# A change to a kernel

A Trainium2 kernel in raw Bass. Each change is traced through the code before it is run; then its result is given, and at the end why.

## The inputs

From the reference program:

~~~python
D_MODEL = 1024
BATCH = 1
SEQ = 256
DEPTH = 2
CONV_WIDTH = 512
CONV_K = 3
SSM_WIDTH = 512
SSM_GROUP = 16
SSM_GROUPS = SSM_WIDTH // SSM_GROUP
SSM_STATE = 64
DT_MIN = 0.001
DT_MAX = 0.1
ATTN_HEADS = 8
HEAD_DIM = 64
ATTN_WIDTH = ATTN_HEADS * HEAD_DIM
IDX_HEADS = 4
IDX_DIM = 64
TOPK_MAX = 256
Q_BLOCK = 128
ROPE_THETA = 10000.0
N_BRANCH = 3
D_FF_DENSE = 2816
N_EXPERTS = 8
TOP_K_EXPERTS = 2
D_FF_EXPERT = 3584
N_DENSE_LAYERS = (DEPTH + 1) // 2
N_MOE_LAYERS = DEPTH // 2
EPS = 1e-6
IN_SIZES = (CONV_WIDTH, CONV_WIDTH, CONV_WIDTH, SSM_WIDTH, ATTN_WIDTH, HEAD_DIM, HEAD_DIM,
            IDX_HEADS * IDX_DIM, IDX_DIM, IDX_HEADS, N_BRANCH * D_MODEL)
IN_COLS = sum(IN_SIZES)
kernel_name = "hybrid_conv_s5_dsa_moe_block"
~~~

The reference program's inputs, by name, type and shape:

~~~text
x: float32 [1, 256, 1024]
ln1_g: float32 [2, 1024]
w_in: float32 [2, 1024, 6084]
conv_w: float32 [2, 3, 512]
ssm_lam_re: float32 [2, 32, 64]
ssm_lam_im: float32 [2, 32, 64]
ssm_log_dt: float32 [2, 32]
ssm_b_re: float32 [2, 32, 64, 16]
ssm_b_im: float32 [2, 32, 64, 16]
ssm_c_re: float32 [2, 32, 16, 64]
ssm_c_im: float32 [2, 32, 16, 64]
ssm_d: float32 [2, 512]
ssm_w_glu: float32 [2, 512, 512]
q_norm_g: float32 [2, 64]
k_norm_g: float32 [2, 64]
w_out_a: float32 [2, 512, 1024]
w_out_b: float32 [2, 512, 1024]
w_out_c: float32 [2, 512, 1024]
w_o: float32 [2, 1024, 1024]
ln2_g: float32 [2, 1024]
ffn_w1: float32 [1, 1024, 2816]
ffn_w3: float32 [1, 1024, 2816]
ffn_w2: float32 [1, 2816, 1024]
router_w: float32 [1, 1024, 8]
moe_w1: float32 [1, 8, 1024, 3584]
moe_w3: float32 [1, 8, 1024, 3584]
moe_w2: float32 [1, 8, 3584, 1024]
~~~

## The kernel

This version passes the check below. Parts that the changes do not touch are left out, as marked.

~~~python
from contextlib import ExitStack
import numpy as np
import concourse.bass as bass
from concourse import mybir
ALU = mybir.AluOpType
ACT = mybir.ActivationFunctionType
F32 = mybir.dt.float32
F32R = mybir.dt.float32r
I32 = mybir.dt.int32
AX_X = mybir.AxisListType.X
P = 128
D = 1024
SEQ = 256
BLOCKS = SEQ // P
DEPTH = 2
KD = D // P
# ... lines 17 to 19 left out
GROUP = 16
STATE = 64
SCHUNKS = (SSM // GROUP) * STATE // P
HEADS = 8
HD = 64
IDX_HEADS = 4
TOPK = min(256, SEQ // 4)
FF_DENSE = 2816
EXPERTS = 8
# ... lines 29 to 33 left out
HALF = 512
CHUNK = 2048
RAW = 6
SPLIT = 3
DENSE_W = 256
DENSE_STRIPES = FF_DENSE // DENSE_W
MOE_STRIPES = FF_EXPERT // HALF
# ... lines 41 to 52 left out
HOP = 2
NCH = SEQ // HOP
# ... lines 55 to 93 left out
def trunk(nc, x, gains, w_in, par, w_glu, w_out_a, w_out_b, w_out_c, w_o, rope, slot_ids, ffn_w1, ffn_w3, ffn_w2,
          router_w, moe_w1, moe_w3, moe_w2, table_store, out):
    with ExitStack() as ctx:
# ... lines 97 to 100 left out
        ps = ctx.enter_context(nc.psum_tensor("ps", [P, 8, HALF], F32))
        raw = sb("raw", [P, RAW, CHUNK])
        w_hi = sb("w_hi", [P, SPLIT, CHUNK], F32R)
        w_lo = sb("w_lo", [P, SPLIT, CHUNK], F32R)
        x_tok = sb("x_tok", [P, BLOCKS, D])
        h_tok = sb("h_tok", [P, BLOCKS, D])
        hT_hi = sb("hT_hi", [P, KD, SEQ], F32R)
        hT_lo = sb("hT_lo", [P, KD, SEQ], F32R)
        ident = sb("ident", [P, P])
# ... lines 110 to 156 left out
        hid = sb("hid", [P, HALF], F32, ffn)
        hidT_hi = sb("hidT_hi", [P, HALF], F32R, ffn)
        hidT_lo = sb("hidT_lo", [P, HALF], F32R, ffn)
# ... lines 160 to 190 left out
        hi_done, lo_done, used = sem("hi_done"), sem("lo_done"), sem("used")
# ... lines 192 to 210 left out
        S = {n: sem(n) for n in names}
# ... lines 212 to 218 left out
        def slot_view(buf, n, shape):
            k, w = shape
            return buf[:, n % (RAW if buf is raw else SPLIT), 0:k * w].rearrange("p (k n) -> p k n", k=k)
        def split_hi(act, n, turns=0, width=CHUNK):
# ... lines 223 to 226 left out
        def split_lo(dve, n, seen=None, width=CHUNK):
# ... lines 228 to 230 left out
        def value(eng, v):
            return v if isinstance(v, int) else eng.snap(v)
# ... lines 233 to 526 left out
        def _(pe):
            def three(dst, x_hi, x_lo, n, tile, first, last):
                hi, lo = tile(w_hi), tile(w_lo)
                pe.matmul(dst, x_hi, hi, start=first, stop=False, skip_group_check=True)
                pe.matmul(dst, x_hi, lo, start=False, stop=False, skip_group_check=True)
                return pe.matmul(dst, x_lo, hi, start=False, stop=last, skip_group_check=True)
# ... lines 533 to 554 left out
            def rows(n, k0, x_hi, x_lo, first, last, bank=0, blocks=BLOCKS, seen=None, block0=None,
# ... lines 556 to 560 left out
                for k, b, h in order:
# ... lines 562 to 569 left out
                    if quarters is not None and k == 1 and (b, h) != (1, 1):
                        mm.then_inc(quarters, 1)
                    if half0 is not None and (k, h) == (1, 0):
                        mm.then_inc(half0, 1)
                mm.then_inc(used, 1)
            def turn_rows(src, bank, ready, seen, done, parts=1):
                for b in range(BLOCKS):
                    for k in range(KD):
                        if k % (KD // parts) == 0:
                            pe.wait_ge(ready, seen + parts * b + k // (KD // parts) + 1)
                        at = (k % 2) * SEQ + b * P
                        tr = pe.transpose(ps[:, bank + k // 2, at:at + P], src[:, b, k * P:k * P + P], ident[:, :])
                        if b == BLOCKS - 1 and k % 2:
                            tr.then_inc(done, 1)
            def norm_turn(i):
                turn_rows(h_tok, 0, S["h_done"], BLOCKS * i, S["hT_ps"])
            def turn_b(layer):
# ... lines 587 to 590 left out
                tr.then_inc(S["bT_ps"], 1)
            def turn_a(layer):
# ... lines 593 to 595 left out
                tr.then_inc(S["aT_ps"], 1)
            def spread_a(layer):
                pe.wait_ge(S["bT_copied"], layer + 1)
                pe.wait_ge(S["aT_copied"], 2 * (layer + 1))
                for c in range(CT):
                    mm = pe.matmul(ps[:, 4 + c // 2, (c % 2) * SEQ:(c % 2 + 1) * SEQ], row_of[:, c * P:c * P + P], a_turned,
                                   start=c % 2 == 0, stop=True, skip_group_check=True)
                mm.then_inc(S["arow_ps"], 1)
            def direct(layer):
                pe.wait_ge(S["folded"], layer + 1)
                pe.wait_ge(S["ba_done"], layer + 1)
                for j in range(SCHUNKS):
                    r, c = 32 * (j % 4), j // 4
                    for i, col in ((0, PAR_CRE), (1, PAR_CIM)):
                        mm = pe.matmul(ps[r:r + 32, 5, c * 32:c * 32 + 32], b_turned[:, i, c, r:r + 32],
                                       par_sb[:, col + 32 * j:col + 32 * j + 32], start=c == 0 and i == 0,
                                       stop=i == 1, skip_group_check=True, tile_position=(0, r))
                mm.then_inc(S["k0_ps"], 1)
            def bu(layer, pair):
# ... lines 615 to 623 left out
                for jj in range(2):
                    c = 2 * (pair // 2) + jj
                    for part in range(2):
                        for s, weights in ((0, ba[:, c, part, :]), (1, b_rows[:, c, part, :])):
                            for q in qs:
                                r = 32 * (q % 4)
                                u2 = su[r:r + 32, c, :].rearrange("p (t s) -> p s t", s=HOP)
                                dst = ps[:, 4 + q % 2, part * SEQ + jj * NCH:part * SEQ + (jj + 1) * NCH]
                                mm = pe.matmul(dst, weights[r:r + 32, :], u2[:, s, :],
                                               start=part == 0 and jj == 0 and s == 0, stop=s == 1,
                                               skip_group_check=True, tile_position=(r, 0))
                mm.then_inc(S["bu_ps"], 1)
            def y_of(layer, quad):
# ... lines 637 to 642 left out
                for jj in range(2):
                    for part, col in ((0, PAR_CRE), (1, PAR_CIM)):
                        for s in range(HOP):
                            for q in range(QUAD * quad, QUAD * (quad + 1)):
                                r = 32 * (q % 4)
                                j = chunk_of(q, jj)
                                dst = ps[r:r + 32, 5, jj * SEQ:(jj + 1) * SEQ].rearrange("p (t s) -> p s t", s=HOP)
                                weights = (ca[:, part, 32 * j:32 * j + 32] if s == 0 else
                                           par_sb[:, col + 32 * j:col + 32 * j + 32])
                                mm = pe.matmul(dst[:, s, :], weights, state_at(q)[:, part, jj, s:s + NCH], start=False,
                                               stop=s == 1 and part == 1, skip_group_check=True, tile_position=(0, r))
                mm.then_inc(S["y_ps"], 1)
            def turn_heads(layer, pairs, done):
                for i, pair in enumerate(pairs):
                    for b in range(BLOCKS):
                        at = (i % 2) * SEQ + b * P
                        tr = pe.transpose(ps[:, 6 + i // 2, at:at + P], h_tok[:, b, pair * P:pair * P + P],
                                          ident[:, :])
                tr.then_inc(S[done], 1)
            def index_scores(layer, b):
# ... lines 663 to 667 left out
                for h in range(IDX_HEADS):
                    r = HD * (h % 2)
                    at = (h // 2) * keys
                    mm = pe.matmul(ps[:, 6 + h % 2, at:at + keys],
                                   qkT[r:r + HD, 5 + h // 2, b * P:b * P + P], qkT[r:r + HD, 7, 0:keys],
                                   start=at == 0, stop=True, skip_group_check=True, tile_position=(r, 0))
                mm.then_inc(S["idx_ps"], 1)
            def logits(layer, i):
# ... lines 676 to 682 left out
                for h in range(4):
                    r = HD * (h % 2)
                    at = (h // 2) * keys
                    mm = pe.matmul(ps[:, 6 + h % 2, at:at + keys],
                                   qkT[r:r + HD, 2 * g + h // 2, b * P:b * P + P], qkT[r:r + HD, 4, 0:keys],
                                   start=at == 0, stop=True, skip_group_check=True, tile_position=(r, 0))
                mm.then_inc(S["logit_ps"], 1)
            def turn_probs(layer, i):
# ... lines 691 to 693 left out
                for kt in range(b + 1):
                    for h in range(4):
                        tr = pe.transpose(ps[:, 6 + kt, h * P:h * P + P], probs[:, h, kt * P:kt * P + P], ident[:, :])
                tr.then_inc(S["pT_ps"], 1)
            def values(layer, i):
# ... lines 699 to 701 left out
                for q in range(4):
                    r, pair = HD * (q // 2), q % 2
                    for kt in range(b + 1):
                        mm = pe.matmul(ps[r:r + HD, 6, pair * P:pair * P + P], v_sb[:, kt, :],
                                       probs_T(kt, q),
                                       start=kt == 0, stop=kt == b, skip_group_check=True, tile_position=(0, r))
                mm.then_inc(S["o_ps"], 1)
            def mixer(layer):
# ... lines 710 to 812 left out
                columns(c0 + C_GB2, 2, 0, 4, HALF, True, False)
                pe.wait_ge(S["yg_lo_done"], layer + 1)
                channels(c0 + C_GLU, 4, 0, yb_hi, yb_lo, True, True)
                columns(c0 + C_GB3, 2, 4, 4, HALF, False, True)
# ... lines 817 to 821 left out
                for i in range(4):
                    pe.wait_ge(S["mixT_lo_done"], 4 * layer + i + 1)
                    rows(c0 + C_WO + i, 2 * i, hT_hi, hT_lo, i == 0, i == 3, block0=S["x_block0"] if i == 3 else None)
            def clear(bank, count):
                for b in range(bank, bank + count):
                    pe.matmul(ps[:, b, 0:P], zero_r[:, :], zero_r[:, :], start=True, stop=False,
                              skip_group_check=True)
            def dense():
                n0 = DENSE0
                def up(n, i, turns):
                    for which, bank, read in ((0, 0, S["sil_done"]), (1, 1, S["hid_done"])):
# ... lines 833 to 855 stand in the diff
                pe.wait_ge(S["zero_made"], 1)
# ... lines 857 to 863 stand in the diff
                        i = 2 * t + 1 + h
# ... lines 865 to 871 stand in the diff
                norm_turn(3)
                pe.wait_ge(S["router_lo_done"], 1)
                for k in range(KD):
                    if k % 2 == 0:
                        pe.wait_ge(S["hT_lo_done"], 12 + k // 2 + 1)
                    dst = ps[0:EXPERTS, 4, 0:SEQ]
                    pe.matmul(dst, router_hi[:, k, :], hT_hi[:, k, :], start=k == 0, stop=False,
                              skip_group_check=True)
                    pe.matmul(dst, router_lo[:, k, :], hT_hi[:, k, :], start=False, stop=False,
                              skip_group_check=True)
                    mm = pe.matmul(dst, router_hi[:, k, :], hT_lo[:, k, :], start=False, stop=k == KD - 1,
                                   skip_group_check=True)
                mm.then_inc(S["logitsT_ps"], 1)
                pe.wait_ge(S["logitsT_copied"], 1)
                for b in range(BLOCKS):
                    tr = pe.transpose(ps[:, 6, b * EXPERTS:(b + 1) * EXPERTS], logits_T[:, b * P:(b + 1) * P],
                                      ident[0:EXPERTS, 0:EXPERTS])
                tr.then_inc(S["logits_ps"], 1)
# ... lines 890 to 892 left out
                pe.matmul(ps[:, 5, 0:8], upper[:, :], sel[:, 0, :], start=True, stop=True, skip_group_check=True)
                pe.matmul(ps[:, 5, 8:16], ones[:, :], sel[:, 0, :], start=False, stop=False, skip_group_check=True)
                pe.matmul(ps[:, 5, 8:16], upper[:, :], sel[:, 1, :], start=False, stop=True, skip_group_check=True)
                pe.matmul(ps[:, 5, 16:24], ones[:, :], sel[:, 0, :], start=False, stop=False, skip_group_check=True)
                pe.matmul(ps[:, 5, 16:24], ones[:, :], sel[:, 1, :], start=False, stop=True, skip_group_check=True)
                pe.matmul(ps[:, 5, 24:25], upper[:, :], ones[:, 0:1], start=False, stop=True,
                          skip_group_check=True).then_inc(S["rank_ps"], 1)
                pe.wait_ge(S["slots_done"], 1)
            def experts(rnd):
                n0 = MOE0 + rnd * EXPERTS * MOE_CHUNKS
                e0 = rnd * EXPERTS
                i0 = DENSE_STRIPES + e0 * MOE_STRIPES
                xT_hi = hidT_hi[:, :].rearrange("p (k t) -> p k t", k=4)
                xT_lo = hidT_lo[:, :].rearrange("p (k t) -> p k t", k=4)
                def up(n, which, i, turns):
                    pe.wait_ge(S["hid_done"] if which else S["sil_done"], i)
                    for half in range(2):
                        m = n + half
                        pe.wait_ge(lo_done, m + 1 + 6 * turns)
                        for k in range(4):
                            kk = 4 * half + k
                            mm = three(ps[:, which, :], xg_hi[:, kk, :], xg_lo[:, kk, :], m,
                                       lambda w: slot_view(w, m, (4, HALF))[:, k, :], kk == 0, kk == KD - 1)
                        mm.then_inc(used, 1)
                def turn_hidden(i):
                    pe.wait_ge(S["hid_done"], i + 1)
                    for k in range(4):
                        tr = pe.transpose(ps[:, 4, k * P:k * P + P], hid[:, k * P:k * P + P], ident[:, :])
                    tr.then_inc(S["hidT_ps"], 1)
                def down(n, i, turns, first=False, last=False):
                    pe.wait_ge(S["hidT_lo_done"], i)
                    for half in range(2):
                        rows(n + half, 2 * half, xT_hi, xT_lo, first and half == 0, False, bank=2, blocks=1,
                             seen=n + half + 1 + 6 * turns, half0=S["y_half"] if last and half == 1 else None)
                def gather(e):
                    pe.wait_ge(S["pick_done"], BLOCKS * (e0 + e + 1))
                    for src, bank in ((h_hi, 4), (h_lo, 6)):
                        for k in range(KD):
                            for b in range(BLOCKS):
                                mm = pe.matmul(ps[:, bank + k // 4, (k % 4) * P:(k % 4) * P + P],
                                               src[:, b, k * P:k * P + P], pick[:, b, :],
                                               start=k % 4 == 0 and b == 0, stop=b == 1, skip_group_check=True)
                        mm.then_inc(S["gather_ps"], 1)
                def find_tokens(e):
                    pe.wait_ge(S["pick_done"], BLOCKS * (e0 + e + 1))
                    for b in range(BLOCKS):
                        mm = pe.matmul(ps[:, 5, 0:1], pick[:, b, :].bitcast(F32), token_id[:, b:b + 1], start=b == 0,
                                       stop=b == 1, skip_group_check=True)
                    mm.then_inc(S["token_ps"], 1)
                def turn_gathered(e):
                    pe.wait_ge(S["xg_loaded"], 16 * (e0 + e))
                    for k in range(KD):
                        tr = pe.transpose(ps[:, 6 + k // 4, (k % 4) * P:(k % 4) * P + P],
                                          xg_tok[:, k * P:k * P + P], ident[:, :])
                        if k % 4 == 3:
                            tr.then_inc(S["gather_ps"], 1)
                def turn_pick(e):
                    for b in range(BLOCKS):
                        tr = pe.transpose(ps[:, 5, b * P:b * P + P], pick[:, b, :].bitcast(F32), ident[:, :])
                    tr.then_inc(S["pickT_ps"], 1)
                def scatter(e, last):
                    scattered = 0 if rnd == 0 else 1 + e
                    pe.wait_ge(S["pickT_done"], scattered + 1)
                    for half in range(2):
                        pe.wait_ge(S["y_lo_done"], 2 * scattered + half + 1)
                        for b in range(BLOCKS):
                            dst = ps[:, 2 + half if b == 0 else 6 + half, :]
                            pe.matmul(dst, pickT[:, b, :], y_hi[:, half * HALF:(half + 1) * HALF], start=True,
                                      stop=False, skip_group_check=True)
                            mm = pe.matmul(dst, pickT[:, b, :], y_lo[:, half * HALF:(half + 1) * HALF], start=False,
                                           stop=True, skip_group_check=True)
                        if last and half == 0:
                            mm.then_inc(S["scatter_half"], 1)
                    mm.then_inc(S["scatter_ps"], 1)
                def expert(e, last):
# ... lines 968 to 998 left out
                    elif not last:
                        pe.wait_ge(S["hidT_lo_done"], i + t)
# ... lines 1001 to 1039 left out
        def _(act):
# ... lines 1041 to 1054 left out
            def turned_hi(i, ready, bank, done):
# ... lines 1056 to 1059 left out
            def sigmoid_gate(layer, c, k, half):
                act.wait_ge(used, MIX0[layer] + c + 2)
# ... lines 1062 to 1091 left out
            def yc_hi(layer):
                act.wait_ge(S["o_copied"], 4 * (layer + 1))
                act.wait_ge(used, MIX0[layer] + C_OA + 2)
                act.activation(flat(yac_hi[:, :, :]), flat(qkT[:, 0:4, :]), ACT.Copy).then_inc(S["yc_hi_done"], 1)
# ... lines 1096 to 1101 left out
            def mixer(layer):
# ... lines 1103 to 1125 left out
                act.wait_ge(used, c0 + C_KV + 2)
                act.wait_ge(S["hT_lo_done"], 4 * (2 * layer + 1))
                kv = ps[:, 0:2, :]
                for to, at, width in ((10, 2, IDX_HEADS), (14, 6, 1), (15, 6, 1), (8, 0, 1), (9, 0, 1)):
                    act.activation(h_tok[:, :, to * HD:(to + width) * HD], kv[:, :, at * HD:(at + width) * HD],
                                   ACT.Copy).then_inc(S["kv_copied"], 1)
                act.activation(v_sb[:, :, :], kv[:, :, HD:2 * HD], ACT.Copy).then_inc(S["kv_copied"], 1)
# ... lines 1133 to 1138 left out
                act.activation(row_of.rearrange("p (j c) -> p j c", c=32),
                               ident[0:SCHUNKS, 0:SCHUNKS].unsqueeze(2).broadcast_to([SCHUNKS, SCHUNKS, 32]),
                               ACT.Copy).then_inc(S["aT_copied"], 1)
# ... lines 1142 to 1144 left out
                act.activation(a_turned, ps[0:SCHUNKS, 7, 0:2 * P], ACT.Copy).then_inc(S["aT_copied"], 1)
# ... lines 1146 to 1148 left out
                act.activation(flat(qkT[:, 5:8, :]), banks(6, 2)[:, 0:3 * SEQ], ACT.Copy).then_inc(S["idxT_copied"], 1)
                act.wait_ge(used, c0 + C_Q + 2)
                act.activation(squares[:, :, 0:HALF], ps[:, 2:4, :], ACT.Square).then_inc(S["sq_done"], 1)
                act.activation(h_tok[:, :, 0:HALF], ps[:, 2:4, :], ACT.Copy).then_inc(S["q_copied"], 1)
# ... lines 1153 to 1156 left out
                act.wait_ge(used, c0 + C_SU + 2)
                act.activation(flat(su[:, :, :]), banks(0, 2), ACT.Copy).then_inc(S["su_copied"], 1)
                sp(8)
                sp(9)
                act.wait_ge(used, c0 + C_AU + 2)
                act.wait_ge(S["ba_done"], layer + 1)
                act.activation(flat(u_t[:, :, :]), banks(2, 2), ACT.Copy).then_inc(S["u_copied"], 1)
                act.wait_ge(S["qkT_ps"], 2 * layer + 1)
                act.activation(flat(qkT[:, 0:4, :]), banks(6, 2), ACT.Copy).then_inc(S["qkT_copied"], 1)
                sp(10)
                act.wait_ge(S["qkT_ps"], 2 * layer + 2)
                act.activation(qkT[:, 4, :], ps[:, 6, 0:SEQ], ACT.Copy).then_inc(S["qkT_copied"], 1)
# ... lines 1169 to 1188 left out
                act.activation(flat(yac_hi[:, :, :]), flat(u_t[:, :, :]), ACT.Copy).then_inc(S["ya_hi_done"], 1)
# ... lines 1190 to 1218 left out
                act.activation(flat(yb_hi[:, :, :]), flat(su[:, :, :]), ACT.Copy).then_inc(S["yg_hi_done"], 1)
# ... lines 1220 to 1223 left out
                act.wait_ge(used, c0 + C_GLU + 1)
                act.activation(flat(u_t[:, :, :]), banks(4, 2), ACT.Sigmoid).then_inc(S["glu_sig"], 1)
                act.wait_ge(S["yb_made"], layer + 1)
                act.activation(flat(yb_hi[:, :, :]), flat(su[:, :, :]), ACT.Copy).then_inc(S["yb_hi_done"], 1)
                sp(30)
                sigmoid_gate(layer, C_GLU, 5, 1)
                sp(31)
                sp(32)
                sp(33)
                turned_hi(layer, S["mixT_ps"], 4, S["mixT_hi_done"])
                sp(34)
            def silu(i, after, width=HALF):
                act.wait_ge(used, after)
                act.wait_ge(S["hid_done"], i)
                act.activation(sil[:, 0:width], ps[:, 0, 0:width], ACT.Silu).then_inc(S["sil_done"], 1)
            def hidden_hi(i, bank):
                act.wait_ge(S["hidT_ps"], i + 1)
# ... lines 1241 to 1246 stand in the diff
                split_hi(act, n + 2)
                turned_hi(1, S["hT_ps"], 0, S["hT_hi_done"])
                split_hi(act, n + 3)
# ... lines 1250 to 1256 stand in the diff
                        m = n + 5 + 3 * h
                        split_hi(act, m, t)
# ... lines 1259 to 1275 stand in the diff
                act.wait_ge(S["router_loaded"], 16)
                act.activation(flat(router_hi[:, :, :]), flat(router_sb[:, :, :]), ACT.Copy)\
                   .then_inc(S["router_hi_done"], 1)
                norm(3)
                turned_hi(3, S["hT_ps"], 0, S["hT_hi_done"])
                for b in range(BLOCKS):
                    act.activation(h_hi[:, b, :], h_tok[:, b, :], ACT.Copy).then_inc(S["h_hi_done"], 1)
                act.wait_ge(S["top_r"], 1)
                act.activation(flat(rt[:, 2]), flat(rt[:, 1]), ACT.Exp).then_inc(S["exp_r"], 1)
            def experts(rnd):
                n0 = MOE0 + rnd * EXPERTS * MOE_CHUNKS
                e0 = rnd * EXPERTS
                i0 = DENSE_STRIPES + e0 * MOE_STRIPES
                def xg(e, turned):
                    act.wait_ge(S["gather_ps"], 2 * (e0 + e) + (2 if turned else 1))
                    act.activation(flat(xg_hi[:, :, :]), banks(6 if turned else 4, 2), ACT.Copy)\
                       .then_inc(S["xg_hi_done"], 1)
                def stripe(i, t, turns):
                    split_hi(act, n0 + 6, turns)
                    hidden_hi(i + t - 1, 4)
# ... lines 1296 to 1299 left out
                def expert(e, last):
                    i = i0 + MOE_STRIPES * e
# ... lines 1302 to 1305 left out
                    if last or rnd > 0:
                        act.wait_ge(S["pickT_ps"], 1 if rnd == 0 else 1 + e + 1)
                        act.activation(flat(pickT[:, :, :]), ps[:, 5, 0:2 * P], ACT.Copy)\
# ... lines 1309 to 1321 left out
                    hidden_hi(i + t, 4)
# ... lines 1323 to 1329 left out
                    else:
                        act.wait_ge(used, n0 + 8 + 6 * (turns + t))
                    if rnd == 0 and not last:
                        act.wait_ge(S["rows_stored"], 16 * e + 16)
                        act.activation(y_sb[:, :], banks(2, 2), ACT.Copy).then_inc(S["y_taken"], 1)
                    for half in range(2 if last or rnd > 0 else 0):
                        if last and half == 1:
                            act.wait_ge(used, n0 + 6 + 6 * (turns + t))
# ... lines 1338 to 1364 left out
        def _(dve):
            own = Chain(dve, dve_step)
            def norm(i, gains, after=None, bank=0):
                def add(b):
# ... lines 1369 to 1372 left out
                    else:
                        dve.wait_ge(used, after)
# ... lines 1375 to 1396 left out
            def turned_lo(i, ready, bank, done):
                for q in range(4):
                    dve.wait_ge(ready, 4 * i + q + 1)
                    dve.tensor_tensor(flat(hT_lo[:, 2 * q:2 * q + 2, :]), ps[:, bank + q, :],
                                      flat(hT_hi[:, 2 * q:2 * q + 2, :]).bitcast(F32), ALU.subtract).then_inc(done, 1)
# ... lines 1402 to 1442 left out
            def conv(layer):
# ... lines 1444 to 1453 left out
                dve.wait_ge(used, MIX0[layer] + C_AB + 2)
# ... lines 1455 to 1513 left out
            def shift(layer, i):
# ... lines 1515 to 1517 left out
                dst = probs[:, :, 0:keys]
# ... lines 1519 to 1530 left out
            def merge_gate(layer, branch, c):
                dve.wait_ge(S["gate_done"], 6 * layer + 2 * (branch + 1))
                for b in range(BLOCKS):
                    if b == 0:
                        dve.wait_ge(S["branch_block0"], 2 * layer + branch + 1)
                    else:
                        dve.wait_ge(used, MIX0[layer] + c + 2)
                    dst = (gate if branch else mixed)[:, b, :]
                    dve.tensor_tensor(dst, gate[:, b, :], banks(2 * b, 2), ALU.mult).then_inc(S["gated"], 1)
# ... lines 1540 to 1543 left out
            def merge_last(layer):
                dve.wait_ge(S["gate_done"], 6 * (layer + 1))
                dve.wait_ge(S["mixed_done"], 5 * layer + 1)
                for q in range(4):
                    if q < 3:
                        dve.wait_ge(S["ob_quarters"], 3 * layer + q + 1)
                    else:
                        dve.wait_ge(used, MIX0[layer] + C_OB + 2)
# ... lines 1552 to 1554 left out
            def sub_hi(dst, whole, hi, done):
                dve.tensor_tensor(dst, whole, hi.bitcast(F32), ALU.subtract).then_inc(done, 1)
# ... lines 1557 to 1559 left out
            def mixer(layer):
# ... lines 1561 to 1608 left out
                dve.wait_ge(used, c0 + C_AC + 2)
# ... lines 1610 to 1665 left out
                dve.tensor_tensor(flat(su[:, :, :]), flat(su[:, :, :]), flat(u_t[:, :, :]), ALU.mult)\
                   .then_inc(S["yb_made"], 1)
                dve.wait_ge(S["yb_hi_done"], layer + 1)
                sub_hi(flat(yb_lo[:, :, :]), flat(su[:, :, :]), flat(yb_hi[:, :, :]), S["yb_lo_done"])
                chunk(30)
                chunk(31)
                chunk(32)
                merge_last(layer)
                turned_lo(layer, S["mixT_hi_done"], 4, S["mixT_lo_done"])
                chunk(33)
                chunk(34)
            def times_up(sil_seen, w3_used, turned, width=HALF):
                dve.wait_ge(S["sil_done"], sil_seen)
                dve.wait_ge(used, w3_used)
                if turned is not None:
                    dve.wait_ge(S["hidT_ps"], turned)
                dve.tensor_tensor(hid[:, 0:width], sil[:, 0:width], ps[:, 1, 0:width], ALU.mult)\
                   .then_inc(S["hid_done"], 1)
            def hidden_lo(seen, bank):
                dve.wait_ge(S["hidT_hi_done"], seen)
                dve.tensor_tensor(hidT_lo[:, :], ps[:, bank, :], hidT_hi[:, :].bitcast(F32), ALU.subtract)\
                   .then_inc(S["hidT_lo_done"], 1)
            def dense():
                n = DENSE0
                split_lo(dve, n)
                split_lo(dve, n + 1)
                norm(1, gain_ff[:, :], DENSE0)
                turned_lo(1, S["hT_hi_done"], 0, S["hT_lo_done"])
                split_lo(dve, n + 2)
                split_lo(dve, n + 3)
                times_up(1, n + 2, None)
                split_lo(dve, n + 4)
                split_lo(dve, n + 5)
                hidden_lo(1, 2)
                split_lo(dve, n + 6)
                invert_den(1)
                with dve.Fori(0, (DENSE_STRIPES - 3) // 2) as t:
                    hi_at = [dve.snap(n + 7 + k + 1 + 6 * t) for k in range(6)]
                    w3_at = [dve.snap(n + 4 + 3 * h + 6 * t) for h in range(2)]
                    i_at = [dve.snap(2 * t + k) for k in range(1, 4)]
                    for h in range(2):
                        m = n + 7 + 3 * h
                        times_up(i_at[h + 1], w3_at[h], i_at[h])
                        split_lo(dve, m, hi_at[3 * h])
                        split_lo(dve, m + 1, hi_at[3 * h + 1])
                        hidden_lo(i_at[h + 1], 2)
                        split_lo(dve, m + 2, hi_at[3 * h + 2])
                m = n + 7 + 6 * ((DENSE_STRIPES - 3) // 2)
                i = DENSE_STRIPES - 2
                times_up(i + 1, m - 3, i)
                split_lo(dve, m)
                split_lo(dve, m + 1)
                hidden_lo(i + 1, 2)
                times_up(i + 2, m, i + 1)
                hidden_lo(i + 2, 2)
            def route():
                split_lo(dve, MOE0)
                split_lo(dve, MOE0 + 1)
                dve.wait_ge(S["router_hi_done"], 1)
                sub_hi(flat(router_lo[:, :, :]), flat(router_sb[:, :, :]), flat(router_hi[:, :, :]),
                       S["router_lo_done"])
                norm(3, gain_ff[:, :], MOE0)
                turned_lo(3, S["hT_hi_done"], 0, S["hT_lo_done"])
                for b in range(BLOCKS):
                    dve.wait_ge(S["h_hi_done"], b + 1)
                    dve.tensor_tensor(h_lo[:, b, :], h_tok[:, b, :], h_hi[:, b, :].bitcast(F32), ALU.subtract)\
# ... lines 1732 to 1740 left out
                for b in range(BLOCKS):
                    own.step(dve.tensor_scalar(gt[:, b, :], lg[:, b, :], rt8[:, b, 1:2], None, ALU.is_gt))
                    own.step(dve.tensor_scalar(eq[:, b, :], lg[:, b, :], rt8[:, b, 1:2], None, ALU.is_equal))
                    own.step(dve.tensor_scalar(shifted_l[:, b, :], lg[:, b, :], rt8[:, b, 0:1], None, ALU.subtract))
# ... lines 1745 to 1780 left out
            def experts(rnd):
                n0 = MOE0 + rnd * EXPERTS * MOE_CHUNKS
                e0 = rnd * EXPERTS
                i0 = DENSE_STRIPES + e0 * MOE_STRIPES
                def lo(n, turns):
                    split_lo(dve, n, value(dve, n + 1 + 6 * turns))
                def xg(e):
                    seen = value(dve, 2 * (e0 + e + 1))
                    dve.wait_ge(S["gather_ps"], seen)
                    dve.tensor_copy(flat(xg_lo[:, :, :]), banks(6, 2)).then_inc(S["xg_lo_done"], 1)
                def xg_turned(e):
                    seen = value(dve, e0 + e + 1)
                    dve.wait_ge(S["xg_hi_done"], seen)
                    dve.tensor_tensor(flat(xg_lo[:, :, :]), banks(6, 2), flat(xg_hi[:, :, :]).bitcast(F32),
                                      ALU.subtract).then_inc(S["xg_lo_done"], 1)
                def tokens(e):
                    seen = value(dve, e0 + e)
                    dve.wait_ge(S["token_ps"], seen)
                    dve.tensor_copy(token_of[:, :], ps[:, 5, 0:1]).then_inc(S["token_done"], 1)
                def stripe(i, t, turns):
                    prev, this = value(dve, i + t), value(dve, i + t + 1)
                    w3_at = value(dve, n0 + 8 + 6 * turns)
                    lo(n0 + 6, turns)
                    hidden_lo(prev, 4)
                    lo(n0 + 7, turns)
                    lo(n0 + 8, turns)
                    lo(n0 + 9, turns)
                    times_up(this, w3_at, prev)
                def y(e, y_used=None):
                    if y_used is not None:
                        dve.wait_ge(used, y_used)
                    for half in range(2):
                        seen = value(dve, half + 1 if rnd == 0 else 2 * (e + 1) + half + 1)
                        part = slice(half * HALF, (half + 1) * HALF)
                        dve.wait_ge(S["y_hi_done"], seen)
                        dve.tensor_tensor(y_lo[:, part], ps[:, 2 + half, :], y_hi[:, part].bitcast(F32),
                                          ALU.subtract).then_inc(S["y_lo_done"], 1)
                def add_to_x(e, last=False):
                    e_at, a_at = value(dve, 1 if rnd == 0 else e + 2), value(dve, acc_before(rnd, e))
                    if last:
# ... lines 1821 to 1824 left out
                    for half in range(2):
                        if last and half == 1:
                            dve.wait_ge(S["scatter_ps"], e_at)
                        for b in range(BLOCKS):
                            dst = x_tok[:, b, half * HALF:(half + 1) * HALF]
                            dve.scalar_tensor_tensor(dst, ps[:, 2 + half if b == 0 else 6 + half, :],
                                                     gate_of[:, b, bass.ds(e, 1)], dst, ALU.mult, ALU.add)\
# ... lines 1832 to 1839 left out
                def expert(e, last):
                    i = i0 + MOE_STRIPES * e
                    turns = MOE_STRIPES * e
                    stripe(i, 1, turns)
                    lo(n0 + 10, turns)
                    if not last:
                        if rnd > 0:
                            dve.wait_ge(S["pickT_ps"], value(dve, e + 2))
                        pick_slots(value(dve, e + 1), rnd)
                    lo(n0 + 11, turns)
                    first = 2
                    if rnd == 0 and not last:
# ... lines 1852 to 1854 left out
                        lo(n0 + 10, turns + 1)
                        lo(n0 + 11, turns + 1)
                    with dve.Fori(first, MOE_STRIPES - 1) as t:
                        stripe(i, t, turns + t - 1)
                        lo(n0 + 10, turns + t - 1)
                        lo(n0 + 11, turns + t - 1)
# ... lines 1861 to 1864 left out
                    if last and rnd == 0:
                        add_rows(1)
                    lo(n0 + 10, turns + t - 1)
                    if not last:
                        (xg_turned if rnd == 0 else xg)(e + 1)
                    if last:
                        hidden_lo(i + t + 1, 4)
                    lo(n0 + 11, turns + t - 1)
                    if last:
                        y(e)
                        add_to_x(e, True)
                        return
                    turned, y_used = value(dve, i + t + 1), value(dve, n0 + 8 + 6 * (turns + t))
                    next_i, w3_at = value(dve, i + t + 2), value(dve, n0 + 10 + 6 * (turns + t))
                    lo(n0 + 6, turns + t)
                    hidden_lo(turned, 4)
                    lo(n0 + 7, turns + t)
                    lo(n0 + 8, turns + t)
                    lo(n0 + 9, turns + t)
                    if rnd > 0:
                        y(e, y_used)
                    lo(n0 + 10, turns + t)
                    times_up(next_i, w3_at, turned)
                    lo(n0 + 11, turns + t)
                    if rnd > 0:
                        add_to_x(e)
                dve.wait_ge(S["slots_loaded"], 16)
                pick_slots(0, rnd)
                if rnd > 0:
                    lo(n0, 0)
                    lo(n0 + 1, 0)
                lo(n0 + 2, 0)
                xg(0)
                lo(n0 + 3, 0)
                lo(n0 + 4, 0)
                times_up(i0 + 1, n0 + 4, i0)
                lo(n0 + 5, 0)
                with dve.Fori(0, EXPERTS - 1) as e:
                    expert(e, False)
                expert(EXPERTS - 1, True)
            gate_sq = flat(gate[:, :, :]).rearrange("p (b h d) -> p b h d", b=BLOCKS, d=HD)[:, :, 0:10, :]
            mixer(0)
            dense()
            mixer(1)
            route()
            experts(0)
            dve.wait_ge(S["most_done"], 1)
            most_tokens = dve.value_load(most_i[0:1, 0:1])
# ... lines 1913 to 1915 left out
        def _(pool):
            own = Chain(pool, pool_step)
            def constants():
                for t in (ident, causal):
# ... lines 1920 to 1922 left out
                pool.affine_select(out=ident[:, :], in_=ident[:, :], compare_op=ALU.not_equal, fill=1.0, base=0,
# ... lines 1924 to 1930 left out
            def load_gain(i, dst):
                pool.dma_start(dst, gains[i].partition_broadcast(P)).then_inc(S["gain_loaded"], 16)
            def make_table(layer, q):
# ... lines 1934 to 1939 left out
                pool.tensor_tensor(cos, s1, s2, ALU.subtract).then_inc(S["table_done"], 1)
# ... lines 1941 to 1967 left out
            def rotary(lo, heads, done):
                cols = slice(lo * HD, (lo + heads) * HD)
# ... lines 1970 to 1997 left out
            def places():
                rows, held, count, so_far, which, part = (place[:, k] for k in range(6))
# ... lines 2000 to 2107 left out
def small_parameters(i):
# ... lines 2109 to 2122 left out
    for g in range(groups):
        j, odd = g // 2, g % 2
        rows = slice(STATE * odd, STATE * odd + STATE)
        cols = slice(GROUP * odd, GROUP * odd + GROUP)
# ... lines 2127 to 2155 left out
~~~

## The check

Each version is built for the chip and then run in the instruction-level simulator with its race detector on. The run must end, and the outputs must be finite and agree with the reference within bounds. A version can fail by a data race, a semaphore race, a deadlock, NaN or inf, wrong values, a read of memory that it has not written, or a refusal by the build. The simulator fills memory that was never written with NaN and refuses most reads of bytes that still belong to an earlier tile. The race detector takes semaphore waits and drains, with what follows from them, as order. Queue order serves between TensorE's matmuls and transposes, except in the row-tile case below; on another engine it does not order a compute instruction's write after an earlier compute instruction's read, whatever the distance. It also counts as data races, when nothing orders them, two engines on one PSUM bank and 32-partition quadrant, reads included; two matmuls from different row tiles of one tiling mode into one bank and quadrant; and two Pool instructions in which different Q7 cores both read or both write the same 16 partitions, the cores being counted from each operand's start partition. A wait on an engine's compute instruction covers its earlier compute instructions. Most reads of SBUF or PSUM bytes last written under another tensor's name are refused, padding included.

## Change 1, to the kernel above

~~~diff
--- before.py
+++ after.py
@@ -833,23 +833,20 @@
                         if i is not None:
                             pe.wait_ge(read, i)
                         pe.wait_ge(lo_done, n + which + 1 + 6 * turns)
+                        hi, lo = (slot_view(w, n + which, (KD, DENSE_W)) for w in (w_hi, w_lo))
                         for k in range(KD):
                             if i is None and which == 0 and k == KD // 2:
                                 pe.wait_ge(S["hT_lo_done"], 8)
-                            for b in range(BLOCKS):
-                                tok = slice(b * P, b * P + P)
-                                mm = three(ps[:, bank, b * DENSE_W:(b + 1) * DENSE_W], hT_hi[:, k, tok],
-                                           hT_lo[:, k, tok], n,
-                                           lambda w: slot_view(w, n + which, (KD, DENSE_W))[:, k, :],
-                                           k == 0 and b == 0, k == KD - 1)
+                            for c in range(DENSE_W // P):
+                                dst = ps[:, bank, c * SEQ:(c + 1) * SEQ]
+                                cols = slice(c * P, (c + 1) * P)
+                                pe.matmul(dst, hi[:, k, cols], hT_hi[:, k, :], start=k == 0 and c == 0, stop=False,
+                                          skip_group_check=True)
+                                pe.matmul(dst, lo[:, k, cols], hT_hi[:, k, :], start=False, stop=False,
+                                          skip_group_check=True)
+                                mm = pe.matmul(dst, hi[:, k, cols], hT_lo[:, k, :], start=False, stop=k == KD - 1,
+                                               skip_group_check=True)
                         mm.then_inc(used, 1)
-                def turn_hidden(i):
-                    pe.wait_ge(S["hid_done"], i + 1)
-                    for k in range(2):
-                        for b in range(BLOCKS):
-                            tr = pe.transpose(ps[:, 2, k * SEQ + b * P:k * SEQ + b * P + P],
-                                              hid[:, b * DENSE_W + k * P:b * DENSE_W + k * P + P], ident[:, :])
-                    tr.then_inc(S["hidT_ps"], 1)
                 x_hi = hidT_hi[:, :].rearrange("p (k t) -> p k t", k=2)
                 x_lo = hidT_lo[:, :].rearrange("p (k t) -> p k t", k=2)
                 norm_turn(1)
@@ -857,7 +854,6 @@
                 clear(4, 4)
                 pe.wait_ge(S["hT_lo_done"], 6)
                 up(n0, None, 0)
-                turn_hidden(0)
                 with pe.Fori(0, (DENSE_STRIPES - 1) // 2) as t:
                     for h in range(2):
                         m = n0 + 2 + 3 * h
@@ -865,7 +861,6 @@
                         up(m, i, t)
                         pe.wait_ge(S["hidT_lo_done"], i)
                         rows(m + 2, 0, x_hi, x_lo, False, False, bank=4, seen=m + 3 + 6 * t)
-                        turn_hidden(i)
                 pe.wait_ge(S["hidT_lo_done"], DENSE_STRIPES)
                 rows(n0 + DENSE_CHUNKS - 1, 0, x_hi, x_lo, False, True, bank=4, block0=S["x_block0"])
             def route():
@@ -1241,6 +1236,11 @@
                 act.activation(hidT_hi[:, :], ps[:, bank, :], ACT.Copy).then_inc(S["hidT_hi_done"], 1)
             def dense():
                 n = DENSE0
+                def made_hi(i, rows_used):
+                    act.wait_ge(S["hid_done"], i + 1)
+                    if rows_used is not None:
+                        act.wait_ge(used, rows_used)
+                    act.activation(hidT_hi[:, :], hid[:, :], ACT.Copy).then_inc(S["hidT_hi_done"], 1)
                 split_hi(act, n)
                 split_hi(act, n + 1)
                 norm(1)
@@ -1250,7 +1250,7 @@
                 silu(0, n + 1)
                 split_hi(act, n + 4)
                 step_sizes(1)
-                hidden_hi(0, 2)
+                made_hi(0, None)
                 decays(1)
                 with act.Fori(0, (DENSE_STRIPES - 3) // 2) as t:
                     for h in range(2):
@@ -1259,17 +1259,17 @@
                         silu(2 * t + h + 1, n + 3 + 3 * h + 6 * t)
                         split_hi(act, m + 1, t)
                         split_hi(act, m + 2, t)
-                        hidden_hi(2 * t + h + 1, 2)
+                        made_hi(2 * t + h + 1, m + 6 * t)
                 last = n + 5 + 6 * ((DENSE_STRIPES - 3) // 2)
                 i = DENSE_STRIPES - 2
                 split_hi(act, last)
                 silu(i, last - 2 + 0)
                 split_hi(act, last + 1)
                 split_hi(act, last + 2)
-                hidden_hi(i, 2)
+                made_hi(i, last)
                 split_hi(act, last + 3)
                 silu(i + 1, last + 1)
-                hidden_hi(i + 1, 2)
+                made_hi(i + 1, last + 3)
             def route():
                 split_hi(act, MOE0)
                 split_hi(act, MOE0 + 1)
~~~

### Trace

1. The hunks in order.
 - PE `dense.up`: the `three` calls per token block become three matmuls per column block `c`, with the weights stationary and `hT_hi`/`hT_lo` moving. They write `ps[:, bank, c*SEQ:(c+1)*SEQ]` in banks 0 and 1; `used` is still incremented once per `which`.
 - PE: `turn_hidden` of `dense` is deleted, with its writes to bank 2, its reads of `hid` and its `S["hidT_ps"]` increment.
 - PE: the calls `turn_hidden(0)` and `turn_hidden(i)` are deleted.
 - ACT: `made_hi(i, rows_used)` is added. It waits on `hid_done` and optionally `used`, then copies `hid` into `hidT_hi` and increments `hidT_hi_done`.
 - ACT: four `hidden_hi(..., 2)` sites become `made_hi`.
 - No hunk touches DVE.

2. The new `up`, shapes and legality. `slot_view(w, n + which, (KD, DENSE_W))` is 8 × 256 = 2048 elements, one full slot. `hi[:, k, cols]` is [128,128], `hT_hi[:, k, :]` is [128,256] and `dst` is [128,256] fp32. Two blocks give 512 columns, exactly one bank. All operands start at partition 0, the stationary and moving operands are in SBUF and the output is in PSUM, so each operand is in a memory that TensorE can use.

3. Does `start=k == 0 and c == 0` harm block `c=1`? At k=0, c=0 the first matmul clears the bits of the whole bank in all four quadrants and sets those of columns 0–255. At k=0, c=1 the first matmul has `start=False`, finds columns 256–511 clear and overwrites. Everything later accumulates. The PSUM page of the Trainium skill describes this as the idiom for two groups on disjoint columns of one bank. No fault here.

4. Layout. Bank 0 now holds hidden channel c*128+p on partition p, at column c*256+token. `silu` and `times_up` are elementwise over 512 columns, so `hid` comes out already transposed. `x_hi` splits `hidT_hi` as `(k t)` with k=2, so t=256, and k matches c. A plain copy of `hid` is therefore a correct `hidT_hi`.

5. `made_hi(0, None)`. It waits `hid_done` ≥ 1. DVE's `times_up(1, n + 2, None)` waits `sil_done` ≥ 1 and `used` ≥ DENSE0+2, writes `hid` and increments. The wait on `used` covers the PE's earlier instructions through the first `up`, so the write to `hidT_hi` comes behind those PE readers. In the loop, with t=0 and h=0, `made_hi(1, n+5)` waits `hid_done` ≥ 2 and `used` ≥ n+5. The row chunk of stripe 0 is m+2 = n0+4, whose increment makes `used` n0+5, so the old readers of `hidT_hi` have finished. With t=0 and h=1, m = n+8: the rows of stripe 1 use n0+7 and leave `used` at n0+8. At the end `made_hi(i, last)`, last = n+29, and `made_hi(i + 1, last + 3)` = n+32 keep the same spacing. These guards close.

6. What does the unchanged DVE `hidden_lo(1, 2)` now read? It waits `hidT_hi_done` ≥ 1 and computes `ps[:, 2, :]` minus `hidT_hi`. Bank 2 was to be filled by the deleted transposes. Its last printed writer is now `norm_turn(1)`, where `turn_rows` at bank 0 puts k=4 and 5 into bank 2. Those bytes are written, finite and ordered: DVE's own `turned_lo(1, ...)` read them after `hT_hi_done`. The result is the wrong residual. It is neither a read of unwritten memory nor a PSUM conflict, since ACT's `turned_hi` read of bank 2 precedes through `hT_hi_done`, and no new PE instruction of `dense` writes bank 2. This would give wrong values if the kernel reached its output.

7. Does any wait still need the removed increment? `times_up` has `if turned is not None: dve.wait_ge(S["hidT_ps"], turned)`. The first call passes `None`. In the DVE loop, `i_at = [2*t+1, 2*t+2, 2*t+3]`, and `times_up(i_at[h + 1], w3_at[h], i_at[h])` for t=0, h=0 is `times_up(2, n+4, 1)`. It waits `sil_done` ≥ 2, `used` ≥ n+4 and `hidT_ps` ≥ 1.

8. Who increments `hidT_ps`? The printed increments are the deleted dense `turn_hidden` and the `turn_hidden` inside `experts`. The old counts agreed with the deleted one: `turn_hidden(0)` made it 1 for `hidden_hi(0, 2)`, which waited i+1 = 1, and DVE waited 1 before overwriting `hid`. Part of layer 0's `mixer` is left out. An increment there would have let that old wait pass before stripe 0 was transposed, so the passing counts agree with none. The experts' increments come later on the PE, behind the rest of `dense` and `route`.

9. The first trip, followed to where each engine stops.
 - DVE passes `hidden_lo(1, 2)` and `split_lo(dve, n + 6)`, enters its loop and stops at `hidT_ps` ≥ 1 with the count at 0.
 - PE, t=0, h=0: `up(n0+2, 1, 0)` waits `sil_done` ≥ 1 and `hid_done` ≥ 1, both met, and leaves `used` at n0+4. `hidT_lo_done` ≥ 1 is met by `hidden_lo(1, 2)`; `rows` on n0+4 then runs.
 - ACT runs `silu(1, n+3)`, which needs `hid_done` ≥ 1, so `sil_done` reaches 2. Its `made_hi(1, n+5)` needs `hid_done` ≥ 2, which only DVE's stopped `times_up` gives.
 - PE, t=0, h=1: for `which=0` `sil_done` ≥ 2 is met. For `which=1` it waits `hid_done` ≥ 2 and stops.

10. Can the stop resolve? DVE needs the PE to increment `hidT_ps`. The only remaining printed increment is in `experts`, beyond the PE's stop, and the PE needs DVE's `hid_done`. ACT needs the same `hid_done`. The cycle holds on every schedule.

11. Could a race come first? ACT's read of `hid` in `made_hi(0, None)` is against DVE's next write of `hid`, which sits behind the wait that never passes. Banks 0 and 1 keep the waits on `sil_done` and `hid_done`: PE writes bank 0 only after `sil_done` ≥ i and bank 1 only after `hid_done` ≥ i. Reads and writes of `hidT_hi` are ordered by `hidT_hi_done` and `hidT_lo_done`. Nothing printed races before the stop.

12. Ranking. The unmet wait `hidT_ps` ≥ 1 in DVE's first loop trip is certain and is met before any output. The stale bank 2 read of step 6 is a second fault, hidden behind it. The forecast is a deadlock in `dense`, with DVE waiting on `hidT_ps` and PE and ACT waiting on `hid_done`.

Verdict before the run: it deadlocks (chance of passing: 2 in 100).

### Result

The version deadlocked.

~~~text
DeadlockException: Deadlock detected!
simulate(): machine quiescent with 6 timeline(s) still parked — deadlock:
  Core 0: DVE waits for PE, PE waits for DVE.
  The program has branches, so an instruction said to be still to come may never run.
  Core 0: DVE is stuck at I-7950 (TensorTensor, kernel.py:1682): hidT_ps (Sem210) is 0 and must be >= 1. PE I-4206 (Matmult, kernel.py:915) would add 1, but comes 1621 instructions after I-2481, where PE is stuck; 16 more instructions would add to it.
  Core 0: PE is stuck at I-2481 (RegisterAlu, just before kernel.py:843): hid_done (Sem209) is 1 and must be >= 2. DVE I-7950 (TensorTensor, kernel.py:1682) would add 1, but DVE is stuck at it; 20 more instructions would add to it.
  Core 0: ACT is stuck at I-6360 (EventSemaphore, just before kernel.py:1243): hid_done (Sem209) is 1 and must be >= 2. DVE I-7950 (TensorTensor, kernel.py:1682) would add 1, but DVE is stuck at it; 20 more instructions would add to it.
  Core 0: SP is stuck at I-10167 (FusedRegOps, just before kernel.py:462): lo_done (Sem107) is 42 and must be >= 43. DVE I-7954 (TensorTensor, kernel.py:229) would add 1, but comes 2 instructions after I-7950, where DVE is stuck; 144 more instructions would add to it.
  Core 0: PL is stuck at I-9891 (DMACopy, kernel.py:1932): x_added (Sem129) is 2 and must be >= 4. DVE I-8010 (TensorTensor, kernel.py:1375) would add 1, but comes 31 instructions after I-7950, where DVE is stuck; 3 more instructions would add to it.
~~~

## Trying a fix

Step 7 found it: `turned` = 1, so DVE at 1682 wants `hidT_ps` (0) >= 1; PE and ACT want `hid_done` (1) >= 2. Step 6's stale bank 2 is mended too, and the experts' `hidden_hi`, whose counts still include `DENSE_STRIPES` = 11 deleted increments.

~~~diff
--- before.py
+++ after.py
@@ -1233,5 +1233,5 @@
                 act.activation(sil[:, 0:width], ps[:, 0, 0:width], ACT.Silu).then_inc(S["sil_done"], 1)
             def hidden_hi(i, bank):
-                act.wait_ge(S["hidT_ps"], i + 1)
+                act.wait_ge(S["hidT_ps"], i + 1 - DENSE_STRIPES)
                 act.activation(hidT_hi[:, :], ps[:, bank, :], ACT.Copy).then_inc(S["hidT_hi_done"], 1)
             def dense():
@@ -1679,10 +1679,11 @@
                 dve.wait_ge(used, w3_used)
                 if turned is not None:
-                    dve.wait_ge(S["hidT_ps"], turned)
+                    dve.wait_ge(S["hidT_lo_done"], turned)
                 dve.tensor_tensor(hid[:, 0:width], sil[:, 0:width], ps[:, 1, 0:width], ALU.mult)\
                    .then_inc(S["hid_done"], 1)
             def hidden_lo(seen, bank):
                 dve.wait_ge(S["hidT_hi_done"], seen)
-                dve.tensor_tensor(hidT_lo[:, :], ps[:, bank, :], hidT_hi[:, :].bitcast(F32), ALU.subtract)\
+                whole = hid[:, :] if bank is None else ps[:, bank, :]
+                dve.tensor_tensor(hidT_lo[:, :], whole, hidT_hi[:, :].bitcast(F32), ALU.subtract)\
                    .then_inc(S["hidT_lo_done"], 1)
             def dense():
@@ -1697,5 +1698,5 @@
                 split_lo(dve, n + 4)
                 split_lo(dve, n + 5)
-                hidden_lo(1, 2)
+                hidden_lo(1, None)
                 split_lo(dve, n + 6)
                 invert_den(1)
@@ -1709,5 +1710,5 @@
                         split_lo(dve, m, hi_at[3 * h])
                         split_lo(dve, m + 1, hi_at[3 * h + 1])
-                        hidden_lo(i_at[h + 1], 2)
+                        hidden_lo(i_at[h + 1], None)
                         split_lo(dve, m + 2, hi_at[3 * h + 2])
                 m = n + 7 + 6 * ((DENSE_STRIPES - 3) // 2)
@@ -1716,7 +1717,7 @@
                 split_lo(dve, m)
                 split_lo(dve, m + 1)
-                hidden_lo(i + 1, 2)
+                hidden_lo(i + 1, None)
                 times_up(i + 2, m, i + 1)
-                hidden_lo(i + 2, 2)
+                hidden_lo(i + 2, None)
             def route():
                 split_lo(dve, MOE0)
~~~

`hidden_lo` precedes each `times_up` that waits on its count, and its wait on `hidT_hi_done` puts ACT's read of `hid`, or the experts' transposes, before the overwrite. The experts' `hidT_ps` now starts from 0, so their first `hidden_hi` wants 1. The residual comes from `hid`. The main risk is a left-out wait on `hidT_ps` or left-out order over the `ffn` bytes; neither seems likely. Chance of passing: 86 in 100.

The patched version passed the check.

The run confirms that the patched version ends, free of reported races and with outputs in bounds; it was not run on a chip. It cures the fault, and the weights stay stationary. The experts' `times_up` now waits for `hidden_lo`, though only the transposes read `hid` there: slightly more order than needed. The wait on `hidT_hi_done` covers ACT's read of `hid`; DVE's own is covered by `hidT_lo_done`. No hunk was tested alone.

## Why change 1 failed

The deciding rule comes from the code: a wait needs an increment that can still run, and one that lies behind the waiting engine's own victims cannot serve. In the passing kernel `turn_hidden(0)` supplied the count, and the same wait kept `hid` from being rewritten before the transposes had read it. A chip would hang likewise, since the semaphore never reaches 1; that was not run.

The trace in hindsight. The forecast was right. Steps 7 to 9 hold and decided it: the unchanged wait, its removed producer, and the walk to each engine's stop.

Step 8 rested partly on left-out mixer lines; the message's count of 0 at the stop closes that doubt. Step 6's stale bank 2 residual is real by the code, but no run showed it alone; the patched version lacks it, because dense's `hidden_lo` reads `hid`. The trace did not mention that the experts' `hidT_ps` waits still counted dense's 11 increments. The patched version subtracts them in `hidden_hi` and moves the wait in `times_up` to `hidT_lo_done`, whose counts the change left alone.

To carry over. When a change deletes a block that increments a semaphore, list every wait on it on all engines, including untouched ones and later phases whose absolute counts include those increments, and every reader of the buffer that block filled.
